# A change to a kernel

A Trainium2 kernel in raw Bass. Each change is traced through the code before it is run; then its result is given, and at the end why.

## The inputs

From the reference program:

~~~python
D_MODEL = 1024
BATCH = 1
SEQ = 256
DEPTH = 2
DEC_BATCH = 8
DEC_SEQ = 4
PAST_LEN = 1024
PAGE_SIZE = 128
HEAD_DIM = 64
ROT_DIM = HEAD_DIM // 4
ROPE_THETA = 500000.0
NORM_EPS = 1e-6
SCALE = HEAD_DIM ** -0.5
NEG_INF = -1e30
TINY = 1e-30
FORCE = 1e9
DIL_PATTERNS = ((128, 1), (512, 4), (2048, 16))
N_DIL = len(DIL_PATTERNS)
A_HEADS = 8
A_KV = 2
A_REP = A_HEADS // A_KV
A_WIDTH = A_HEADS * HEAD_DIM
A_QBLOCK = 128
B_WIDTH = D_MODEL // 2
CONV_W = 3
C_HEADS = 8
C_KV = 2
C_REP = C_HEADS // C_KV
C_WIDTH = C_HEADS * HEAD_DIM
CMP_LEN = 32
CMP_STRIDE = 16
CMP_HIDDEN = 2 * HEAD_DIM
SLC_BLOCK = 64
SLC_TOP = 16
WIN_C = 512
BAND = 128
C_QBLOCK = 64
N_NSA_ROWS = 4
N_BRANCH = 3
IN_NAMES = tuple(n for n, _ in IN_SPLITS)
IN_OFFSETS = tuple(int(v) for v in np.cumsum([w for _, w in IN_SPLITS])[:-1])
N_IN = sum(w for _, w in IN_SPLITS)
kernel_name = 'hybrid_dilated_conv_nsa_decoder_step'
~~~

The reference program's inputs, by name, type and shape:

~~~text
x_prompt: float32 [1, 256, 1024]
x_sample: float32 [8, 4, 1024]
cache_dil1_kv: float32 [2, 8, 128, 2, 2, 64]
cache_dil4_kv: float32 [2, 8, 512, 2, 2, 64]
cache_dil16_kv: float32 [2, 8, 1024, 2, 2, 64]
cache_win_kv: float32 [2, 8, 512, 2, 2, 64]
state_conv: float32 [2, 8, 2, 512]
cache_nsa_kv: float32 [2, 80, 128, 4, 2, 64]
page_table: int32 [8, 8]
norm_g: float32 [2, 1024]
w_in: float32 [2, 1024, 9752]
conv_w: float32 [2, 3, 512]
cmp_pe_k: float32 [2, 32, 64]
cmp_pe_v: float32 [2, 32, 64]
cmp_wk1: float32 [2, 2048, 128]
cmp_wk2: float32 [2, 128, 64]
cmp_wv1: float32 [2, 2048, 128]
cmp_wv2: float32 [2, 128, 64]
w_up_a: float32 [2, 512, 1024]
w_up_b: float32 [2, 512, 1024]
w_up_c: float32 [2, 512, 1024]
w_out: float32 [2, 1024, 1024]
final_norm_g: float32 [1024]
~~~

## The kernel

This version passes the check below. Parts that the changes do not touch are left out, as marked.

~~~python
import concourse.bass as bass
from concourse import mybir
import collections
import numpy as np
FP32 = mybir.dt.float32
BF16 = mybir.dt.bfloat16
I32 = mybir.dt.int32
R32 = mybir.dt.float32r
ALU = mybir.AluOpType
ACT = mybir.ActivationFunctionType
AX = mybir.AxisListType
P = 128
D_MODEL = 1024
KT = D_MODEL // P
DEPTH = 2
SEQ = 256
REQ = 8
NEW = 4
NS = REQ * NEW
T = SEQ + NS
# ... lines 21 to 27 left out
HD = 64
HALF_ROT = 8
THETA = 500000.0
KV = 2
REP = 4
HEADS = KV * REP
# ... lines 34 to 36 left out
WIDTH = 512
WT = WIDTH // P
# ... lines 39 to 48 left out
RB = REQ // HB
PARTS = (P, P, NS)
TOK0 = (0, P, 2 * P)
G_TOK = 7
KEYED = ("d1", "d4", "d16", "win", "slc")
NK = len(KEYED)
VW = NK * P
# ... lines 56 to 65 stand in the diff
S_MIX, S_WIN = D4, D4 + MIX
S_WNEW = S_WIN + WIN
S_SNEW = S_WNEW + NS
S_SLC = S_SNEW + NS
# ... lines 70 to 74 left out
    at, out = 0, {}
# ... lines 76 to 80 left out
    layer = 0
def of_layer(key, layer):
    return (Now.layer if layer is None else layer, key)
class Signal:
    def __init__(self, nc, name, keys, by=1):
        self.sem, self.by, self.name = nc.alloc_semaphore(name), by, name
        self.place = {k: i + 1 for i, k in enumerate(keys)}
        assert len(self.place) == len(keys), name
        self.raised = 0
    def inc(self, key, layer=None):
        self.raised += 1
        assert self.place[of_layer(key, layer)] == self.raised, (self.name, key)
        return self.sem, self.by
    def at(self, key, layer=None):
        return self.sem, self.by * self.place[of_layer(key, layer)]
class Ring:
# ... lines 97 to 103 left out
        self.slot, self.nth, self.fills, self.last = {}, {}, {}, {}
# ... lines 105 to 113 left out
    def buf(self, key, layer=None):
        return self.slot[of_layer(key, layer)]
    def fill(self, key, layer=None):
        return self.full[self.buf(key, layer)], self.by
    def is_full(self, key, layer=None):
        return self.full[self.buf(key, layer)], self.by * self.fills[of_layer(key, layer)]
    def release(self, key):
        k = of_layer(key, None)
        assert k not in self.released, k
        self.released.add(k)
        return self.free[self.slot[k]], 1
    def is_free(self, key):
        return self.free[self.buf(key)], self.nth[of_layer(key, None)] - 1
    def is_used(self, key, layer=None):
        return self.free[self.buf(key, layer)], self.nth[of_layer(key, layer)]
    def before(self, key):
        return self.last[of_layer(key, None)]
def wait(eng, sem_value):
    if sem_value[1] > 0:
# ... lines 133 to 139 stand in the diff
    if br == "C":
        return [("slc", "win")]
    return [A_TYPES] if qt == 0 else [A_TYPES[0:2], A_TYPES[2:3]]
# ... lines 143 to 150 left out
def steps(layer):
# ... lines 152 to 158 left out
    for i in range(len(TILES)):
        out.append(("proj", i))
        if i < 12:
# ... lines 162 to 190 stand in the diff
        step = [("feat",) + feats.pop(0)]
        return step + (splits(("feat", (n + 2) // 4), (n + 2) % 4) if n + 2 < len(FEATS) else []) + \
            ([("pages", 0)] if n == 20 else [("pages", 1), ("pages", 2)] if n == 23 else [])
    tail = lambda i: [("pturn", units[i], 1)] if i >= 0 and len(unit_turns(units[i])) > 2 else []
    blocks = {(0, 1): [("gates",)], (10, 0): [("ghid",)],
              (11, 0): [("ghidt",)], (12, 0): [("gkc",), ("gvc",)], (13, 0): [("cscore", 0)], (14, 0): [("cturn", 0)],
# ... lines 197 to 202 stand in the diff
            out += (tail(i - 2) if u[0] == "C" else []) + [("exp", u)] + next_feat() + \
                (tail(i - 2) if u[0] == "A" else []) + late + [("scale", u)]
# ... lines 205 to 212 left out
        if i >= 1:
            out.append(("pturn", units[i - 1], 0))
        if i % 2:
# ... lines 216 to 223 stand in the diff
    out += [("sscore", 0, "d4"), ("pv", units[-2])] + part(0, 0, 1, 0) + \
           [("sscore", 0, "mix"), ("cturn", 1), ("pturn", units[-1], 0)] + part(0, 0, 1, 1) + \
           [("sexp", 0, "A"), ("cpv", 1), ("pv", units[-1]), ("gateC", 1), ("sscore", 0, "win"), ("sscore", 0, "new")] + part(0, 0, 0, 0) + \
           [("sturn", 0, "d4")] + part(0, 0, 0, 1) + \
# ... lines 228 to 251 left out
    for j, (fh, i) in enumerate(items):
        if j == 0:
            continue
        for q in range(4):
# ... lines 256 to 262 left out
            if q < 2 and j == 1:
                out += [("soC", 1)] if q == 0 else [("sgateC", 1), ("osplit", 2)]
            if ahead < 6:
# ... lines 266 to 272 stand in the diff
    out = sum(starts[0:4], []) + halves(0, 0) + sum(starts[4:], []) + halves(0, 1)
    out.append((0, ("round", ("tok", 0), 2)))
    for layer in range(DEPTH):
# ... lines 276 to 285 left out
def trunk_program(nc, a, o):
    ALL = program_steps()
# ... lines 288 to 293 left out
    all_of = lambda *kinds: [(layer, s) for layer, s in ALL if s[0] in kinds]
    layered = lambda keys: [(layer, k) for layer in LAYERS for k in keys]
    place, row_end = {}, [0]
    def sb(name, shape, dt=FP32):
# ... lines 298 to 300 left out
        return nc.alloc_sbuf_tensor_at(name, shape, dt, offset=SBUF_BASE + place[name])
    def rounded(name, shape, tail="_r"):
# ... lines 303 to 305 left out
    ones = sb("ones", [P, P])
# ... lines 307 to 329 left out
    kvp = sb("kvp", [P, 4608])
# ... lines 331 to 339 left out
    g_rows = old[:, 2180:2180 + P]
    g_hid, g_hidp, g_hidt = [old[:, 2820 + 64 * i:2820 + 64 * i + 2 * KV * NCP] for i in range(3)]
# ... lines 342 to 349 stand in the diff
    mT = long[:, 0:KT * T].rearrange("p (k n) -> p k n", k=KT)
    qTC = sb("qTC", [P, REP, SEQ])
# ... lines 352 to 363 left out
    PT = sb("PT", [P, 2, 768])
    swapped = PT[:, :, :].rearrange("p s n -> p (s n)")[:, 0:REP * T].rearrange("p (r n) -> p r n", r=REP)
# ... lines 366 to 369 left out
    xg_low = rounded("kvp", [P, 4608])[:, 0:KT * T].rearrange("p (k n) -> p k n", k=KT)
    xg = short[:, 0:KT * T].rearrange("p (k n) -> p k n", k=KT)
    rnB, total = short[:, KT * T:(KT + 1) * T], short[:, (KT + 1) * T:(KT + 1) * T + 3 * P]
# ... lines 373 to 379 stand in the diff
    qTC_high = rounded("qTC", [P, 1024], "_high")
    m_low = [long_r[:, ft, :] for ft in range(KT)]
# ... lines 382 to 390 left out
    ustate = sb("ustate", [P, WT, 2 + REQ * 2])
    ustart = sb("ustart", [P, WT, REQ, 2])
# ... lines 393 to 398 stand in the diff
    kcz = sb("kcz", [P, KV, 32])
    PTc = [sb(f"PTc{hb}", [64, P]) for hb in range(HB)]
    small = sb("small", [P, 256])
    def col(at, n=1):
        return small[:, at:at + n]
    rn, eps = col(0, 3), col(3)
# ... lines 405 to 415 left out
    least, which, hitv, dropv = col(173), col(174), col(176, 16), col(192, 16)
    slcx = col(208, 3)
    sgt = sb("sgt", [P, HB, 3, HEADS])
    ps = [nc.alloc_psum_tensor(f"bank{i}", [P, 512], FP32) for i in range(8)]
    pj_keys = []
    tr_keys, sc_keys, o_keys, pt_keys = [], [], [], []
    for layer, s in ALL:
        k = s[0]
        if k in ("proj", "gc", "feat", "gkc", "gvc", "kc", "vc", "gate", "up", "down", "imp", "impsum"):
            pj_keys.append((layer, s))
        if k in ("gates", "ghid"):
# ... lines 427 to 433 stand in the diff
        if k == "score":
            sc_keys += [(layer, s + (g,)) for g in range(KV)]
# ... lines 436 to 444 left out
    TR = Ring(nc, "turn_bank", tr_keys, 2)
# ... lines 446 to 449 left out
    tr = lambda k: ps[2 + TR.buf(k)]
# ... lines 451 to 481 left out
    def place_used_by(layer, k):
        sooner = [(z, j) for z in range(layer + 1) for j in (loads if z < layer else loads[0:loads.index(k)])]
# ... lines 484 to 518 left out
    sig = lambda name, keys, by=1: Signal(nc, name, layered(keys), by)
    layer_in = sig("layer_in", ["all"], 16 * 5)
# ... lines 521 to 528 stand in the diff
    xn_split = sig("xn_split", range(KT))
    high_done = Signal(nc, "weights_rounded", all_of("round"))
    split_done = Signal(nc, "weights_split", all_of("split"))
    o_split = sig("outputs_split", list(range(3)))
    ROPED = [s[1:] for s in of("rope")]
    roped = sig("roped", ROPED)
# ... lines 535 to 547 left out
    kc_done = sig("kc_roped", ["p", 0, 1])
# ... lines 549 to 552 left out
    so_done = sig("rows_out_ready", of("soA", "soC"))
    b_ready = sig("mixer_b_ready", list(range(WT)))
# ... lines 555 to 561 stand in the diff
    first_in = [nc.alloc_semaphore(f"first_weights{q}_in") for q in range(4)]
    g_in, const_in, late_in = [nc.alloc_semaphore(n) for n in ("norm_g_in", "constants_in", "late_constants_in")]
    set_up, y_ready, y_out = [nc.alloc_semaphore(n) for n in ("set_up", "y_ready", "y_out")]
# ... lines 565 to 570 left out
        before = tanhs[i - 4]
# ... lines 572 to 581 left out
        before = PTR.before(key)
        return pt_used(*before) if before else (None, 0)
    def big_used(layer, key):
        kind = key[0]
# ... lines 586 to 597 left out
        kind, which, hb = key
# ... lines 599 to 612 left out
    CONSTS = [(rot_c[:, :], a["rot_c"]), (rot_s[:, :], a["rot_s"]), (ident[:, :], a["ident"])]
    LATE = [(page_no[:, :], a["page_table"]), (identb[:, :], a["identb"]), (masks[:, :], a["masks"]),
# ... lines 615 to 617 left out
    def page_numbers(queue, z):
        queue.wait_ge(late_in, 16 * len(LATE))
        return [{i: queue.value_load(page_no[0:1, hb * RB * PAGES + i:hb * RB * PAGES + i + 1], min_val=0,
                                     max_val=NPH - 1) for i in page_share(("cmp", 1 - z, hb), z)}
                for hb in range(HB)]
    def load_pages(queue, key, z, numbers, requests=range(RB)):
        kind, which, hb = key
        if key in page_keys[0:2]:
            queue.wait_ge(*big_used(Now.layer, split_keys[page_keys.index(key) - 2]))
        elif key == ("slc", 0, 1):
            queue.wait_ge(*big_used(Now.layer, ("kA", 1)))
        elif key == ("slc", 1, 1):
            queue.wait_ge(*pages_used(Now.layer, ("cmp", requests[0] // 2, 1)))
        else:
            queue.wait_ge(*pages_used(*PG[z].before(key)))
        for i in page_share(key, z):
            b, g = divmod(i, PAGES)
            if b in requests:
                src = a["pool"][Now.layer, bass.ds(numbers[hb][i], 1), :, which + 2 * (kind == "slc"), :]
                queue.dma_start(pgb(key)[:, b, g, :], src.rearrange("a p n -> (a p) n")).then_inc(*PG[z].fill(key))
    with nc.Block() as block:
        @block.sync
        def _(sp):
            Now.layer = 0
            def load_x(i):
                sp.dma_start(x[:, 2 * i:2 * i + 2, :], a["x"][:, 2 * i:2 * i + 2, :]).then_inc(x_in[i], 16)
            def load_first(q):
                sp.dma_start(split_part(bigb(("tok", 0)), ("tok", 0), q), split_part(a["w_tok"][0, 0], ("tok", 0), q))\
                    .then_inc(first_in[q], 16)
# ... lines 647 to 652 stand in the diff
                load_first(q)
            for dst, src in CONSTS:
                sp.dma_start(dst, src).then_inc(const_in, 16)
            for layer in LAYERS:
# ... lines 657 to 659 left out
                def copy_cache(name, b):
                    old, new = a["cache_" + name], o["kept_" + name]
                    n = old.shape[2]
                    src = old[layer, b, NEW:n, :].rearrange("n c -> (n c)").rearrange("(s e) -> s e", s=16)
                    dst = new[layer, b, 0:n - NEW, :].rearrange("n c -> (n c)").rearrange("(s e) -> s e", s=16)
                    sp.dma_start(dst, src).then_inc(copied, 16)
                for key in loads:
                    if (layer, key) == (0, ("feat", 0)):
                        numbers = page_numbers(sp, 1)
# ... lines 669 to 696 left out
                    if kind == "tok":
                        dst, src = buf[:, :], a["w_tok"][layer, key[1]]
                    elif kind == "feat":
                        dst, src = buf[:, :], a["w_feat"][layer, key[1]]
                    elif kind == "kA":
                        dst, src = buf[:, 0:RB * 896], a["k_a"][layer, key[1]]
                    elif kind == "vA":
                        dst, src = buf[:, 0:RB * 896], a["v_a"][layer, key[1]]
                    elif kind == "win":
                        dst, src = buf[:, :], a["kv_win"][layer, key[1]]
                    elif kind == "gate":
                        dst, src = buf[:, :], a["w_gate"][layer, key[1], key[2]]
                    elif kind == "up":
                        dst, src = buf, a["w_up"][layer, key[1], key[2]]
                    else:
                        dst, src = buf[:, :], a["w_out"][layer, key[1]]
                    sp.dma_start(dst, src).then_inc(*ring_of(key).fill(key))
                    if key == ("feat", 5):
                        sp.wait_ge(*SC.is_full(("score", ("A", 1, REP - 1), 1, KV - 1)))
                        sp.dma_start(long[:, :], a["w1"][layer]).then_inc(*w1_in.inc("all"))
# ... lines 717 to 722 left out
            for i in range(KT // 2):
                sp.wait_ge(y_ready, i + 1)
                sp.dma_start(o["y"][:, 2 * i:2 * i + 2, :], xnT[:, 2 * i:2 * i + 2, :]).then_inc(y_out, 16)
            sp.wait_ge(copied, 16 * DEPTH * len(copies))
# ... lines 727 to 737 stand in the diff
            n_stores, n_new = 0, 0
# ... lines 739 to 761 stand in the diff
                elif k == "pairs":
                    pool.wait_ge(*PJ.is_used(("proj", TILES.index(("cmp", 1)))))
                    n_stores += store(o["raw_rows"][layer], raw_cmp, stored)
                elif s == ("vturn", 3):
                    for j in (2, 3):
                        pool.wait_ge(*TR.is_used(("vturn", j)))
                    n_stores += store(o["values_prompt"][layer], v_prompt, stored)
                    n_new += store(o["values_new"][layer], v_new)
                elif k == "scale" and s[1][0] == "C":
                    u = s[1]
                    slot = UNITS.index(u) % 2
# ... lines 773 to 795 left out
        def _(pe):
            mm = nc.tensor.matmul
# ... lines 798 to 809 left out
            def transposes(key, parts):
                wait(pe, TR.is_free(key))
                for i, (out, in_) in enumerate(parts):
                    n = in_.shape[0]
                    last = nc.tensor.transpose(out, in_, ident[0:n, 0:n])
                last.then_inc(*TR.fill(key))
            for layer, s in ALL:
# ... lines 817 to 825 stand in the diff
                        for tt in range(3):
# ... lines 827 to 835 stand in the diff
                                  start=True, stop=True, skip_group_check=True)
                    last.then_inc(*TR.fill(s))
                elif k == "proj":
                    g, q4 = divmod(s[1], 4)
                    wait(pe, PJ.is_free(s))
                    wh, wl = parts_of(("tok", g), q4)
                    precise(pj(s)[:, 0:T], lambda c: (wh[:, c, :], wl[:, c, :]),
                            lambda c: (xg_high[:, c, :], xg_low[:, c, :]), KT, ("tok", g), q4,
                            lambda c: x_split.at(("start", c))).then_inc(*PJ.fill(s))
                elif k == "gc":
                    wait(pe, PJ.is_free(s))
# ... lines 847 to 853 left out
                    last.then_inc(*PJ.fill(s))
                elif k == "gct":
                    pe.wait_ge(*PJ.is_used(("gc",)))
                    if layer == 0:
                        pe.wait_ge(late_in, 16 * len(LATE))
                    wait(pe, TR.is_free(s))
                    for tt in range(3):
                        last = mm(tr(s)[0:PARTS[tt], 32 * tt:32 * tt + 24], gcT[:, TOK0[tt]:TOK0[tt] + PARTS[tt]],
                                  group_sum[:, :], start=True, stop=True, skip_group_check=True)
# ... lines 863 to 869 stand in the diff
                                        prod[:, TOK0[tt]:TOK0[tt] + PARTS[tt]]) for tt in range(3)])
                    else:
                        n = PARTS[j - 1]
                        transposes(s, [(tr(s)[0:n, P * i:P * (i + 1)], raw_v[:, i, TOK0[j - 1]:TOK0[j - 1] + n])
                                       for i in range(4)])
                elif k == "feat":
                    i = FEATS.index(s[1:])
                    item = ("feat", i // 4)
                    wait(pe, PJ.is_free(s))
                    q4 = i % 4
                    wh, wl = parts_of(item, q4)
                    precise(pj(s)[:, 0:T], lambda c: (wh[:, c, :], wl[:, c, :]),
                            lambda c: (xnT_high[:, c, :], xnT_low[:, c, :]), KT, item, q4).then_inc(*PJ.fill(s))
                elif k == "score":
                    _, u, j = s
# ... lines 885 to 891 stand in the diff
                        for g in range(KV):
                            rows = slice(HD * g, HD * (g + 1))
                            q = qTA[rows, A_TYPES.index(t), r, P * qt:P * (qt + 1)] if br == "A" else \
# ... lines 895 to 897 left out
                            if t == unit_types(u)[j][-1]:
                                last.then_inc(*SC.fill(s + (g,)))
                elif k == "pturn":
                    u = s[1]
                    slot = UNITS.index(u) % 2
                    pe.wait_ge(*(a_scaled if u[0] == "A" else c_scaled).at(u))
# ... lines 904 to 907 left out
                elif k == "pv":
                    u = s[1]
                    br, qt, r = u
# ... lines 911 to 1143 left out
                elif k == "gate":
                    _, fh, i, q4 = s
                    wait(pe, PJ.is_free(s))
                    wh, wl = parts_of(("gate", fh, i), q4)
                    precise(pj(s)[:, 0:T], lambda c: (wh[:, c, :], wl[:, c, :]),
                            lambda c: (xnT_high[:, c, :], xnT_low[:, c, :]), KT, ("gate", fh, i), q4)\
                        .then_inc(*PJ.fill(s))
                elif k == "up":
                    _, fh, i, q4 = s
                    pe.wait_ge(*o_split.at(i))
                    wait(pe, PJ.is_free(s))
                    wh, wl = parts_of(("up", fh, i), q4)
                    precise(pj(s)[:, 0:T], lambda c: (wh[:, c, :], wl[:, c, :]),
                            lambda c: (oT_high[i][:, c, :], oT_low[i][:, c, :]), WT, ("up", fh, i), q4)\
                        .then_inc(*PJ.fill(s))
                elif k == "down":
                    _, nh, q4 = s
                    wait(pe, PJ.is_free(s))
                    wh, wl = parts_of(("down", nh), q4)
                    precise(pj(s)[:, 0:T], lambda c: (wh[:, c, :], wl[:, c, :]),
                            lambda c: (m_high[c], m_low[c]), KT, ("down", nh), q4,
                            lambda c: merged.at((c // 4, 2, c % 4))).then_inc(*PJ.fill(s))
        @block.scalar
# ... lines 1167 to 1173 stand in the diff
                if k == "start":
                    i = s[1]
                    if i == 0:
                        f(unused[:, layer:layer + 1], eps, ACT.Sqrt)
                    if layer == 0:
                        if i == 0:
                            act.wait_ge(g_in, 16)
                        act.wait_ge(x_in[i // 2], 16)
                    else:
# ... lines 1183 to 1189 stand in the diff
                    if i >= 2:
                        act.wait_ge(*summed.at(("square", max(i - 2, 1))))
# ... lines 1192 to 1213 stand in the diff
                    j = s[1]
                    if j == 0:
                        slc = slice(VCOL["slc"], VCOL["slc"] + P)
# ... lines 1217 to 1219 left out
                        last.then_inc(*TR.release(s))
                    else:
                        f(v_prompt[:, j - 1, 0:512] if j < 3 else v_new[:, 0:512], tr(s)[0:PARTS[j - 1], :], ACT.Identity,
                          scale=rn[0:PARTS[j - 1], j - 1:j]).then_inc(*TR.release(s))
                elif k == "round":
                    item, q = s[1:]
                    if (layer, item) == (0, ("tok", 0)):
                        act.wait_ge(first_in[q], 16)
# ... lines 1228 to 1252 left out
                elif k == "feat":
                    kind, kt = s[1:]
# ... lines 1255 to 1265 left out
                elif k == "exp":
                    u = s[1]
                    slot = UNITS.index(u) % 2
                    br, qt, r = u
# ... lines 1270 to 1328 left out
                elif k == "osplit":
# ... lines 1330 to 1335 left out
                    f(oT_high[i], oT[i][:, :, :], ACT.Copy).then_inc(*o_rounded.inc(i))
                elif k == "sscore" and s[2][0:3] != "slc":
# ... lines 1338 to 1340 left out
                    f(srow[:, c0:c0 + n], sc(s)[:, 0:n], ACT.Copy).then_inc(*SC.release(s))
# ... lines 1342 to 1347 left out
                elif k == "cmpt":
                    act.wait_ge(*TR.is_full(s))
                    f(PTc[s[1]][:, :], tr(s)[0:64, 0:P], ACT.Copy).then_inc(*TR.release(s))
                elif k == "gate":
                    act.wait_ge(*PJ.is_full(s))
                    act.wait_ge(*tanh_free(s))
                    f(tanh[:, tanh_slot[s], :], pj(s)[:, 0:T], ACT.Tanh, scale=0.5).then_inc(*PJ.release(s))
        @block.vector
        def _(dve):
# ... lines 1357 to 1367 stand in the diff
                ins.then_inc(dchain, 1)
                dve.wait_ge(dchain, n_link[0])
# ... lines 1370 to 1373 left out
            def turn_pairs(part, turned):
                n = part.shape[1]
                cos, sin = (rot_n[:, z, :].unsqueeze(1).to_broadcast([P, n, T]) for z in range(2))
                link(v.stream_shuffle(turned, part, SWAP))
                v.tensor_tensor(turned, turned, sin, ALU.mult)
                link(v.tensor_tensor(part, part, cos, ALU.mult))
                return part, turned
# ... lines 1381 to 1385 left out
            for layer, s in ALL:
                Now.layer = layer
                k = s[0]
                if k == "start" and layer < DEPTH:
                    i = s[1]
                    dve.wait_ge(*x_rounded.at(s))
# ... lines 1392 to 1403 stand in the diff
                        v.tensor_copy(total[:, 0:T], squared_x[0][:, 0:T]).then_inc(*summed.inc(s))
                    else:
                        dve.wait_ge(*summed.at(("square", i - 1)))
                        v.tensor_tensor(total[:, 0:T], total[:, 0:T], squared_x[i % 2][:, 0:T], ALU.add)\
# ... lines 1408 to 1422 stand in the diff
                    dve.wait_ge(*PJ.is_full(s))
                    v.tensor_tensor(raw_cmp[:, TILES[s[1]][1], :], pj(s)[:, 0:T], rnB, ALU.mult).then_inc(*PJ.release(s))
                elif k == "norm":
# ... lines 1426 to 1428 left out
                elif k == "nlow":
                    i = s[1]
                    dve.wait_ge(*norm_rounded.at(("norm", i)))
                    v.tensor_tensor(xnT_low[:, i, :], xnT[:, i, :], xnT_high[:, i, :].bitcast(FP32), ALU.subtract)\
                        .then_inc(*xn_split.inc(i))
                elif k == "y":
                    two = slice(2 * s[1], 2 * s[1] + 2)
                    dve.wait_ge(*TR.is_full(("spread",)))
# ... lines 1437 to 1447 left out
                elif k == "osplit":
                    i = s[1]
                    dve.wait_ge(*o_rounded.at(i))
# ... lines 1451 to 1485 stand in the diff
                        dve.wait_ge(*PJ.is_used(("proj", TILES.index(("cmp", kind)))))
                    dve.wait_ge(*layer_in.at("all"))
                    for kv in range(KV):
# ... lines 1489 to 1493 left out
                elif k == "feat":
                    kind, kt = s[1:]
# ... lines 1496 to 1537 left out
                        v.scalar_tensor_tensor(oT[0 if kind == "za" else 2][:, kt, :], tn, 1.0, pj(s)[:, 0:T],
                                               ALU.add, ALU.mult).then_inc(*PJ.release(s))
                elif k == "score":
                    _, u, j = s
                    br, qt, r = u
# ... lines 1543 to 1578 left out
                elif k == "scale":
                    u = s[1]
                    br, qt, r = u
# ... lines 1582 to 1616 left out
                elif k == "hid" and s[3:] == (1, 1):
# ... lines 1618 to 1623 left out
                    last.then_inc(*PJ.release(key))
                elif k == "hid" and s[3:] == (0, 1):
# ... lines 1626 to 1637 left out
                    last.then_inc(*PJ.release(key))
# ... lines 1639 to 1641 left out
                    v.scalar_tensor_tensor(hid[kind], hidt, 1.0, hidp, ALU.add, ALU.mult)\
                        .then_inc(*hid_done.inc(s))
# ... lines 1644 to 1650 stand in the diff
                    cos, sin = (z[:, 0:min(n, 64)].unsqueeze(1).to_broadcast([P, max(n // 64, 1), min(n, 64)])
                                for z in (blk_c, blk_s))
                    link(v.stream_shuffle(turned, part, SWAP))
# ... lines 1654 to 1661 left out
                    last.then_inc(*kc_done.inc(who))
                elif k == "gates":
# ... lines 1664 to 1668 left out
                    last.then_inc(*PJ.release(s))
# ... lines 1670 to 1727 left out
                elif k in ("soA", "soC"):
# ... lines 1729 to 1747 left out
                    for j, (c, coef) in enumerate(terms):
                        src = ob(okey)[:, c:c + HD]
# ... lines 1750 to 1761 left out
                elif k in ("sgateA", "sgateC"):
# ... lines 1763 to 1765 left out
                    for par in range(2):
                        rows = slice(HD * par, HD * (par + 1))
                        src = tr(s)[rows, 0:P].rearrange("p (b z c t) -> p z c b t", b=RB, z=2, t=NEW)[:, par, :, :, :]
# ... lines 1769 to 1851 left out
    at, total = mask_at()
# ... lines 1853 to 1868 left out
    A = {}
# ... lines 1870 to 1872 left out
    at, cols = 0, {}
# ... lines 1874 to 1961 left out
        new = z[:, SEQ:].reshape(DEPTH, REQ, NEW, 2, KV, HD)
# ... lines 1963 to 1969 left out
~~~

## The check

Each version is built for the chip and then run in the instruction-level simulator with its race detector on. The run must end, and the outputs must be finite and agree with the reference within bounds. A version can fail by a data race, a semaphore race, a deadlock, NaN or inf, wrong values, a read of memory that it has not written, or a refusal by the build. The simulator fills memory that was never written with NaN and refuses most reads of bytes that still belong to an earlier tile.

## Change 1, to the kernel above

~~~diff
--- before.py
+++ after.py
@@ -56,10 +56,11 @@
 VCOL = {n: P * i for i, n in enumerate(KEYED)}
 A_TYPES = ("d1", "d4", "d16")
 FILLS_BANK = (("A", 0, REP - 1), ("A", 1, REP - 1), ("C", 1, REP - 1))
-TILES = [("v", t) for t in ("d1", "d4", "d16", "win")] + [("k", t) for t in KEYED[0:4]] + \
-        [("k", "slc"), ("cmp", 0), ("cmp", 1), ("v", "slc")] + [("q", t, r) for t in range(4) for r in range(REP)]
+TILES = [("k", t) for t in KEYED] + [("cmp", 0), ("cmp", 1)] + [("q", t, r) for t in range(4) for r in range(REP)] + \
+        [("v", t) for t in KEYED]
 V_SLC = TILES.index(("v", "slc"))
-K_FIRST, K_SLC = TILES.index(("k", "d1")), TILES.index(("k", "slc"))
+V_FIRST, K_SLC = TILES.index(("v", "d1")), TILES.index(("k", "slc"))
+RAW_AFTER = {("q", 2, 0): ("k", 0), ("q", 3, 0): ("q", 0), ("v", "d1"): ("q", 1), ("v", "slc"): ("k", 1)}
 ROPES = {TILES.index(("k", "win")): ("k", 0), K_SLC: ("k", 1)} | \
         {TILES.index(("q", t, REP - 1)): ("q", t) for t in range(4)}
 MIX = P + K16 + 3 * NS
@@ -133,7 +134,7 @@
         eng.wait_ge(*sem_value)
 def prompt_units():
     return [(br, qt, r) for br in "AC" for qt in range(2) for r in range(REP)]
-FEATS = [("zc", kt) for kt in range(WT)] + [("za", kt) for kt in range(WT)] + \
+FEATS = [("za", kt) for kt in range(WT)] + [("zc", kt) for kt in range(WT)] + \
         [(kind, kt) for kt in range(WT) for kind in ("h", "c", "b", "zb")]
 def unit_types(u):
     br, qt, _ = u
@@ -162,29 +163,25 @@
             if i + 3 < 14:
                 out.append(of_tile("round", i + 3))
             out.append(of_tile("split", i + 2))
-        root, first = (0, 1) if layer else (3, 4)
+        if layer == 0 and i < 2:
+            out += [("square", 4 * i + z) for z in range(4)]
+        root = 0 if layer else 2
         if i == root:
-            out.append(("root",))
-        elif i == first:
-            out += [("spread",), ("rots",), ("norm", 0), ("norm", 1)]
-        elif first < i < first + 3:
-            n = 2 * (i - first)
-            out += [("nlow", n - 2), ("nlow", n - 1), ("norm", n), ("norm", n + 1)]
-        elif i == first + 3:
-            out += [("nlow", 4), ("nlow", 5)]
-        elif 12 < i < 16:
-            out += [("nlow", z) for z in range(6, KT) if z == i - 8] + [("norm", z) for z in range(6, KT) if z == i - 7]
+            out += [("root",), ("rots",)]
+        elif i == root + 2:
+            out.append(("rnt",))
+        out += [("nlow", z) for z in range(KT) if z == i - 20] + [("norm", z) for z in range(KT) if z == i - 19]
         if i < 12:
             pass
         elif i < 14:
             out += tile_splits(2 * i - 10, 2 * i - 9)
         elif i + 4 < len(TILES) + 2:
             out += tile_splits(i + 4)
-        if i in ROPES and ROPES[i] != ("q", 3):
+        if i in ROPES:
             out.append(("rope",) + ROPES[i])
         if i == TILES.index(("cmp", 1)):
             out.append(("pairs",))
-    out += [("gc",)] + [("vturn", j) for j in range(4)] + [("gct",)]
+    out += [("vturn", 1), ("vturn", 2), ("gc",), ("vturn", 3), ("vturn", 0)]
     units, feats, late = prompt_units(), list(FEATS), []
     def next_feat():
         n = len(FEATS) - len(feats)
@@ -197,6 +194,8 @@
               (14, 1): [("cpv", 0), ("gateC", 0)], (15, 0): [("cscore", 1)]}
     for i, u in enumerate(units):
         out.append(("score", u, 0))
+        if i == 0:
+            out.append(("gct",))
         if len(unit_types(u)) == 2:
             out += next_feat() + tail(i - 2) + [("score", u, 1)] + late
         else:
@@ -216,8 +215,6 @@
             out += next_feat()
         if len(unit_types(u)) == 2:
             out.append(("scale", u))
-        if i < 2:
-            out.append(("rope", "q", 3, i))
         out += blocks.get((i, 1), [])
     def part(hb, kind, p, bp):
         return [("hid", hb, kind, p, bp)]
@@ -266,7 +263,7 @@
                 out += splits(("up",) + items[ahead], q2)
     return [(layer, s) for s in out]
 def start(layer, i):
-    return [(layer, ("start", i)), (layer, ("square", i))]
+    return [(layer, ("start", i))] + [(layer, ("square", i))] * (layer > 0)
 def program_steps():
     halves = lambda layer, q: [(layer, (kind, ("tok", 0), q)) for kind in ("round", "split")]
     starts = [start(0, i) for i in range(KT)]
@@ -342,8 +339,7 @@
     w_gc = sb("w_gc", [P, KT, 32])
     gct = sb("gct", [P, 3, 24])
     oT = [sb(f"oT_{m}", [P, WT, T]) for m in "abc"]
-    raw_k = [oT[1][:, 0:4, :], oT[0][:, 0:1, :]]
-    raw_q = [oT[1], oT[0], oT[1], oT[0]]
+    raw_q = [oT[0], oT[2], oT[1], oT[0]]
     raw_v = oT[2]
     qTA = long[:, 0:3 * REP * SEQ].rearrange("p (t r n) -> p t r n", t=3, r=REP)
     w1 = long[:, :].rearrange("p (k l n) -> p k l n", k=2, l=16)
@@ -373,7 +369,6 @@
     squared_x = [PT[:, i, 0:3 * P] for i in range(2)]
     diag = PT[:, 0, 3 * P:6 * P]
     rot_n = kvp[:, KT * T:(KT + 2) * T].rearrange("p (z n) -> p z n", z=2)
-    swapped_late = kvp[:, 1280:1280 + 2 * T].rearrange("p (r n) -> p r n", r=2)
     gcT = short[:, 2048 + KT * 32:2048 + KT * 32 + T]
     oT_low = [rounded(f"oT_{m}", [P, WT, T]) for m in "abc"]
     long_r, qTC_r = rounded("long", [P, 14, T]), rounded("qTC", [P, 2, T])
@@ -393,6 +388,7 @@
     conv_w = sb("conv_w", [P, WT, 3])
     tanh = sb("tanh", [P, 4, T])
     prod = sb("prod", [P, T])
+    raw_k = [oT[1][:, 0:4, :], prod[:, :].unsqueeze(1)]
     w2 = sb("w2", [P, 2, HD])
     pe_c = sb("pe_c", [P, 2, 16])
     pe_b = sb("pe_b", [P, 2])
@@ -427,7 +423,7 @@
             pj_keys.append((layer, s))
         if k == "hid" and s[4] == 0:
             pj_keys.append((layer, s[0:4]))
-        if k in ("root", "spread", "vturn", "gct", "ghidt", "cturn", "cmpt", "sturn", "sgateA", "sgateC"):
+        if k in ("root", "rnt", "spread", "vturn", "gct", "ghidt", "cturn", "cmpt", "sturn", "sgateA", "sgateC"):
             tr_keys.append((layer, s))
         if k == "pturn":
             tr_keys += [(layer, s[0:2] + (j,)) for j in turns_in(*s[1:])]
@@ -521,8 +517,8 @@
     w1_in = sig("w1_in", ["all"], 16)
     x_rounded = Signal(nc, "x_rounded", all_of("start"))
     x_split = Signal(nc, "x_split", [z for z in all_of("start") if z[0] < DEPTH])
-    squared = Signal(nc, "squared", [z for z in all_of("square") if z[0] or z[1][1] == KT - 1])
-    summed = Signal(nc, "squares_summed", [z for z in all_of("square") if z[1][1] < KT - 1])
+    squared = Signal(nc, "squared", all_of("square"))
+    summed = Signal(nc, "squares_summed", [z for z in all_of("square") if z != (DEPTH, ("square", KT - 1))])
     inverted = Signal(nc, "norm_factor_ready", all_of("root"))
     normed = sig("normed", of("norm"))
     norm_rounded = sig("norm_rounded", of("norm"))
@@ -555,7 +551,7 @@
     o_rounded = sig("outputs_rounded", list(range(3)))
     merged = sig("merged", [s[1:] for s in of("up") if s[2]])
     pv_done = sig("values_weighted", [s for s in of("pv", "spv") if s[-1] not in FILLS_BANK + ("slc1",)])
-    dchain, pchain = nc.alloc_semaphore("dve_link"), nc.alloc_semaphore("pool_link")
+    dchain = nc.alloc_semaphore("dve_link")
     stored, stored_new = nc.alloc_semaphore("prompt_stored"), nc.alloc_semaphore("new_stored")
     copied = nc.alloc_semaphore("caches_copied")
     x_in = [nc.alloc_semaphore(f"x{i}_in") for i in range(KT // 2)]
@@ -647,6 +643,7 @@
             load_x(0)
             load_x(1)
             load_first(0)
+            sp.wait_ge(x_in[1], 16)
             load_x(2)
             load_x(3)
             for q in range(1, 4):
@@ -727,11 +724,10 @@
             sp.wait_ge(y_out, 16 * (KT // 2))
         @block.gpsimd
         def _(pool):
-            n_link = [0]
-            def link(ins):
-                n_link[0] += 1
-                ins.then_inc(pchain, 1)
-                pool.wait_ge(pchain, n_link[0])
+            pool.wait_ge(first_in[3], 16)
+            for dst, src in LATE:
+                pool.dma_start(dst, src).then_inc(late_in, 16)
+            numbers = page_numbers(pool, 0)
             def store(dst, src, done=stored_new):
                 pool.dma_start(dst, src).then_inc(done, 16)
                 return 1
@@ -739,23 +735,7 @@
             for layer, s in ALL:
                 Now.layer = layer
                 k = s[0]
-                if k == "square" and layer == 0:
-                    i = s[1]
-                    pool.wait_ge(x_in[i // 2], 16)
-                    own = total[:, 0:T] if i == 0 else squared_x[i % 2][:, 0:T]
-                    done = nc.gpsimd.tensor_tensor(own, x[:, i, :], x[:, i, :], ALU.mult)
-                    if i == 0:
-                        done.then_inc(*summed.inc(s))
-                    elif i < KT - 1:
-                        link(done)
-                        pool.wait_ge(*summed.at(("square", i - 1)))
-                        nc.gpsimd.tensor_tensor(total[:, 0:T], total[:, 0:T], own, ALU.add).then_inc(*summed.inc(s))
-                    else:
-                        done.then_inc(*squared.inc(s))
-                        for dst, src in LATE:
-                            pool.dma_start(dst, src).then_inc(late_in, 16)
-                        numbers = page_numbers(pool, 0)
-                elif s == ("rope", "k", 1):
+                if s == ("rope", "k", 1):
                     pool.wait_ge(*roped.at(("k", 1)))
                     n_stores += store(o["keys_prompt"][layer], kT[:, :, :], stored)
                     n_new += store(o["keys_new"][layer], kTn[:, :, :])
@@ -817,9 +797,13 @@
                 Now.layer = layer
                 k = s[0]
                 if k == "root":
+                    pe.wait_ge(set_up, 4)
+                    wait(pe, TR.is_free(s))
+                    if layer < DEPTH:
+                        pe.wait_ge(*summed.at(("square", KT - 1)))
+                        mm(tr(s)[:, 0:T], ones[:, :], total[:, 0:T], start=True, stop=True).then_inc(*TR.fill(s))
+                        continue
                     pe.wait_ge(*summed.at(("square", KT - 2)))
-                    pe.wait_ge(set_up, 6)
-                    wait(pe, TR.is_free(s))
                     for n, part in enumerate((total, squared_x[(KT - 1) % 2])):
                         if n:
                             pe.wait_ge(*squared.at(("square", KT - 1)))
@@ -827,9 +811,13 @@
                             last = mm(tr(s)[:, tt:tt + 1], part[:, P * tt:P * (tt + 1)], ones[:, 0:1],
                                       start=(n == 0 and tt == 0), stop=(n == 1), skip_group_check=True)
                     last.then_inc(*TR.fill(s))
+                elif k == "rnt":
+                    pe.wait_ge(*inverted.at(("root",)))
+                    pe.wait_ge(const_in, 16 * len(CONSTS))
+                    transposes(s, [(tr(s)[0:PARTS[tt], tt:tt + 1], rnB[0:1, TOK0[tt]:TOK0[tt] + PARTS[tt]])
+                                   for tt in range(3)])
                 elif k == "spread":
                     pe.wait_ge(*inverted.at(("root",)))
-                    pe.wait_ge(const_in, 16 * len(CONSTS))
                     wait(pe, TR.is_free(s))
                     for tt, n in enumerate(PARTS):
                         last = mm(tr(s)[:, P * tt:P * tt + n], ones[0:n, :], diag[0:n, P * tt:P * tt + n],
@@ -863,7 +851,7 @@
                     last.then_inc(*TR.fill(s))
                 elif k == "vturn":
                     j = s[1]
-                    for i in [V_SLC] if j == 0 else range(2, 4):
+                    for i in [V_SLC] if j == 0 else range(V_FIRST + 2, V_FIRST + 4):
                         pe.wait_ge(*PJ.is_used(("proj", i)))
                     if j == 0:
                         transposes(s, [(tr(s)[0:PARTS[tt], P * tt:P * (tt + 1)],
@@ -885,7 +873,7 @@
                     br, qt, r = u
                     nk = P * (qt + 1)
                     if r == 0 and j == 0:
-                        pe.wait_ge(*roped.at(("q", 2) if br == "A" else ("q", 3, 1)))
+                        pe.wait_ge(*roped.at(("q", 2 if br == "A" else 3)))
                     for g in range(KV):
                         wait(pe, SC.is_free(s + (g,)))
                     for i, t in enumerate(unit_types(u)[j]):
@@ -1167,7 +1155,7 @@
         def _(act):
             f = nc.scalar.activation
             act.dma_start(gT[:, :, :], a["norm_g"]).then_inc(g_in, 16)
-            act.wait_ge(set_up, 6)
+            act.wait_ge(set_up, 4)
             for layer, s in ALL:
                 Now.layer = layer
                 k = s[0]
@@ -1183,7 +1171,7 @@
                         act.wait_ge(*PJ.is_used(("down", i // 4, i % 4), layer - 1))
                     f(xg_high[:, i, :] if layer < DEPTH else xg[:, i, :], x[:, i, :], ACT.Identity,
                       scale=gT[:, layer, i:i + 1]).then_inc(*x_rounded.inc(s))
-                elif k == "square" and layer:
+                elif k == "square":
                     i = s[1]
                     if layer == DEPTH:
                         act.wait_ge(*PJ.is_used(("down", i // 4, i % 4), layer - 1))
@@ -1192,22 +1180,23 @@
                     f(squared_x[i % 2][:, 0:T], x[:, i, :], ACT.Square).then_inc(*squared.inc(s))
                 elif k == "root":
                     act.wait_ge(*TR.is_full(s))
-                    f(rn, tr(s)[:, 0:3], ACT.Sqrt, bias=eps, scale=1.0 / D_MODEL).then_inc(*TR.release(s))
-                elif k == "spread" and layer < DEPTH:
+                    dst, src = (rnB, tr(s)[:, 0:T]) if layer < DEPTH else (rn, tr(s)[:, 0:3])
+                    f(dst, src, ACT.Sqrt, bias=eps, scale=1.0 / D_MODEL).then_inc(*TR.release(s))
+                elif k == "rnt":
                     act.wait_ge(*TR.is_full(s))
-                    f(rnB, tr(s)[:, 0:T], ACT.Copy).then_inc(*TR.release(s))
+                    f(rn[:, 0:2], tr(s)[:, 0:2], ACT.Copy)
+                    f(rn[0:NS, 2:3], tr(s)[0:NS, 2:3], ACT.Copy).then_inc(*TR.release(s))
                 elif k == "norm":
                     act.wait_ge(*normed.at(s))
                     f(xnT_high[:, s[1], :], xnT[:, s[1], :], ACT.Copy).then_inc(*norm_rounded.inc(s))
                 elif k == "proj" and TILES[s[1]][0] != "cmp":
                     i = s[1]
-                    g, q4 = divmod(i, 4)
                     act.wait_ge(*PJ.is_full(s))
                     kind = TILES[i][0]
-                    if kind == "q" and q4 == 0:
-                        act.wait_ge(*roped.at((("k", 0), ("k", 1), ("q", 0), ("q", 1))[g - 3]))
-                    dst = raw_q[g - 3][:, q4, :] if kind == "q" else prod[:, :] if i == V_SLC else \
-                        raw_v[:, q4, :] if kind == "v" else raw_k[i // K_SLC][:, q4, :]
+                    if TILES[i] in RAW_AFTER:
+                        act.wait_ge(*roped.at(RAW_AFTER[TILES[i]]))
+                    dst = raw_q[TILES[i][1]][:, TILES[i][2], :] if kind == "q" else raw_k[i // K_SLC][:, i % K_SLC, :] \
+                        if kind == "k" else prod[:, :] if i == V_SLC else raw_v[:, i - V_FIRST, :]
                     f(dst, pj(s)[:, 0:T], ACT.Copy, scale=SCALE if kind == "q" else 1.0).then_inc(*PJ.release(s))
                 elif k == "vturn":
                     act.wait_ge(*TR.is_full(s))
@@ -1357,11 +1346,9 @@
             v = nc.vector
             v.memset(eps, EPS).then_inc(set_up, 1)
             v.memset(ones[:, :], 1.0).then_inc(set_up, 1)
-            v.memset(total[:, T:3 * P], 1.0).then_inc(set_up, 1)
-            v.memset(squared_x[1][:, T:3 * P], 0.0).then_inc(set_up, 1)
             v.memset(qblk[:, :, :, :], 0.0).then_inc(set_up, 1)
             v.memset(kcz[:, :, :], 0.0).then_inc(set_up, 1)
-            dve.wait_ge(set_up, 6)
+            dve.wait_ge(set_up, 4)
             n_link = [0]
             def link(ins):
                 n_link[0] += 1
@@ -1392,12 +1379,12 @@
                     v.scalar_tensor_tensor(xg_low[:, i, :], x[:, i, :], gT[:, layer, i:i + 1],
                                            xg_high[:, i, :].bitcast(FP32), ALU.mult, ALU.subtract)\
                         .then_inc(*x_split.inc(s))
-                elif k == "square" and layer:
+                elif k == "square":
                     i = s[1]
-                    if i == 0:
+                    if layer == DEPTH and i == 0:
                         v.memset(total[:, T:3 * P], 1.0)
                         v.memset(squared_x[1][:, T:3 * P], 0.0)
-                    if i == KT - 1:
+                    if (layer, i) == (DEPTH, KT - 1):
                         continue
                     dve.wait_ge(*squared.at(s))
                     if i == 0:
@@ -1408,15 +1395,18 @@
                             .then_inc(*summed.inc(s))
                 elif k == "root":
                     dve.wait_ge(*TR.is_used(s))
+                    if layer < DEPTH:
+                        v.reciprocal(rnB, rnB).then_inc(*inverted.inc(s))
+                        dve.wait_ge(*inverted.at(s))
+                        continue
                     link(v.reciprocal(rn, rn))
-                    if layer == 0:
-                        dve.wait_ge(const_in, 16 * len(CONSTS))
                     for tt, n in enumerate(PARTS):
                         last = v.tensor_scalar(diag[0:n, P * tt:P * tt + n], ident[0:n, 0:n], rn[0:n, tt:tt + 1], None,
                                                ALU.mult)
                     last.then_inc(*inverted.inc(s))
                 elif k == "rots":
-                    dve.wait_ge(*TR.is_used(("spread",)))
+                    if layer == 0:
+                        dve.wait_ge(const_in, 16 * len(CONSTS))
                     v.tensor_tensor(rot_n[:, 0, :], rot_c[:, :], rnB, ALU.mult)
                     link(v.tensor_tensor(rot_n[:, 1, :], rot_s[:, :], rnB, ALU.mult))
                 elif k == "proj" and TILES[s[1]][0] == "cmp":
@@ -1451,35 +1441,27 @@
                     v.tensor_tensor(oT_low[i][:, :, :], oT[i][:, :, :], oT_high[i].bitcast(FP32), ALU.subtract)\
                         .then_inc(*o_split.inc(i))
                 elif k == "rope":
-                    kind, t = s[1:3]
+                    kind, t = s[1:]
                     i = next(j for j in ROPES if ROPES[j] == (kind, t))
-                    g = i // 4
-                    for j in range(max(4 * g, i - 1), i + 1):
+                    for j in {max(i - 1, 0), i}:
                         dve.wait_ge(*PJ.is_used(("proj", j)))
-                    sooner = ROPED[ROPED.index(s[1:]) - 1]
                     if s[1:] != ROPED[0]:
-                        dve.wait_ge(*roped.at(sooner))
-                    if (kind, t) == ("q", 3):
-                        reps = slice(2 * s[3], 2 * s[3] + 2)
-                        part, turned = turn_pairs(raw_q[t][:, reps, :], swapped_late)
-                    elif kind == "q":
-                        reps = slice(0, REP)
-                        part, turned = turn_pairs(raw_q[t][:, reps, :], swapped[:, reps, :])
-                    else:
-                        part, turned = turn_pairs(raw_k[t], swapped[:, 0:raw_k[t].shape[1], :])
+                        dve.wait_ge(*roped.at(ROPED[ROPED.index(s[1:]) - 1]))
+                    source = raw_q[t][:, :, :] if kind == "q" else raw_k[t]
+                    part, turned = turn_pairs(source, swapped[:, 0:source.shape[1], :])
                     if kind == "k":
                         types = slice(4 * t, min(4 * t + 4, NK))
                         v.tensor_tensor(kT[:, types, :], part[:, :, 0:SEQ], turned[:, :, 0:SEQ], ALU.add)
                         last = v.tensor_tensor(kTn[:, types, :], part[:, :, SEQ:T], turned[:, :, SEQ:T], ALU.add)
                     else:
-                        dst = qTA[:, t, :, :] if t < 3 else qTC[:, reps, :]
+                        dst = qTA[:, t, :, :] if t < 3 else qTC[:, :, :]
                         v.tensor_tensor(dst, part[:, :, 0:SEQ], turned[:, :, 0:SEQ], ALU.add)
                         for kv in range(KV):
                             rows = slice(HD * kv, HD * (kv + 1))
                             new, new_turned = (z[rows, :, SEQ:T].rearrange("p r (b t) -> p b r t", b=REQ)
                                                for z in (part, turned))
                             out = qblk[rows, t, :, :].rearrange("p h (b k r t) -> p (h b) k r t", b=RB, k=KV, r=REP)
-                            last = v.tensor_tensor(out[:, :, kv, reps, :], new, new_turned, ALU.add)
+                            last = v.tensor_tensor(out[:, :, kv, :, :], new, new_turned, ALU.add)
                     last.then_inc(*roped.inc(s[1:]))
                 elif k == "pairs":
                     for kind in range(2):
@@ -1644,7 +1626,7 @@
                 elif k in ("gkc", "kc"):
                     who = "p" if k == "gkc" else s[1]
                     dve.wait_ge(*PJ.is_used(s))
-                    dve.wait_ge(*(roped.at(("q", 3, 1)) if who == "p" else kc_done.at("p" if who == 0 else 0)))
+                    dve.wait_ge(*(roped.at(("q", 3)) if who == "p" else kc_done.at("p" if who == 0 else 0)))
                     n = NCP if k == "gkc" else 256
                     part, turned = kcr[:, 0:n], kct[:, 0:n]
                     by_block = lambda z: z.rearrange("p (b n) -> p b n", n=min(n, 64))
~~~

### Trace

1. Hunks in the diff's order.
 - TILES becomes k x5 (0-4), cmp (5, 6), q x16 (7-22), v x5 (23-27). V_FIRST=23, V_SLC=27, K_SLC=4. RAW_AFTER is new.
 - FEATS puts za before zc.
 - steps: layer 0 squares move into tiles 0 and 1. root and rots come at tile 0 or 2, rnt two tiles later. norm runs at tiles 19-26, nlow at 20-27. The tail is vturn 1, vturn 2, gc, vturn 3, vturn 0, and gct follows the first score.
 - The split q3 rope is gone, and start() drops layer 0 squares.
 - raw_q is oT 0, 2, 1, 0. raw_k[1] is prod. swapped_late is gone.
 - TR keys gain rnt. squared and summed get wider key lists. pchain is gone.
 - SP waits on x_in[1]. Pool loads LATE after first_in[3] and loses its squares.
 - PE root gets a ones-matmul into 288 columns, and rnt transposes rnB. vturn waits use V_FIRST. score waits on q 3.
 - ACT: set_up 4, squares on layer 0, root into rnB, rnt into rn, RAW_AFTER waits.
 - DVE: four set_up memsets, layer 0 sums, reciprocal of rnB, rots, one-piece ropes, gkc wait.

2. set_up. The increments left are eps, ones, qblk and kcz, which makes 4. DVE, PE and ACT wait for 4. The dropped memsets covered `total[:, T:3*P]` and `squared_x[1][:, T:3*P]`. The new root reads only `total[:, 0:T]` below DEPTH, and at DEPTH both memsets are issued at i == 0. No unwritten tail is read.

3. Layer 0 squares. ACT start(0,i) has already waited on `x_in[i // 2]` for all eight tiles. Square 0 and square 1 write squared_x[0] and [1]. At i=2 and i=3 ACT waits for `summed.at(("square", 1))`, and at i=7 for square 5, so each buffer has been read before reuse. DVE copies square 0 into total and adds 1 to 7, each after summed i-1. The list of summed omits only (DEPTH, square 7), and DVE skips exactly that one, so counts and keys agree. PE root waits for square 7.

4. root, rnt and rots. The matmul output is 288 fp32, inside one 2 KiB bank. ACT writes Sqrt to rnB and releases. DVE waits is_used, inverts in place, increments inverted and waits for it before rots. rnt takes rnB[0:1, 128] against ident[0:1, 0:1] into [128, 1], and the last part is 32 rows. It waits for inverted and for const_in, so ident is present. Three start flags in one bank clear bits and not data, as the Trainium skill's PSUM page says, and nothing accumulates here. ACT copies rn[:, 0:2] and 32 rows of column 2, so the never-written rows of column 2 are not touched. rots waits for const_in on layer 0.

5. Raw buffers. Could a projection overwrite a source before its rope?
 - k 0-3 go to oT[1], and q2 reuses it after `("k", 0)`.
 - q0 goes to oT[0], and q3 reuses it after `("q", 0)`.
 - q1 goes to oT[2], and v d1 reuses it after `("q", 1)`.
 - k slc goes to prod: i=4 gives 4//4=1 and 4%4=0. v slc reuses prod after `("k", 1)`.
 The indices for v are i-23 = 0..3. Each reuse is closed by RAW_AFTER.

6. Rope waits. For k 1, {3, 4} is waited; for q 0, {9, 10}. ACT evicts these in order, and both PJ slots are covered. swapped shares PT with squared_x, but DVE reaches the first rope after root's is_used, which follows the last sum.

7. gcT starts at 2048 + 256 = 2304 in short, and rnB starts at 8·288 = 2304, the same bytes. Could gc's eviction destroy rnB too early? gc follows tile 27. The last norm, norm 7, is at tile 26, and ACT waits on `normed.at(s)` for it; DVE is in order as well. rnt is far earlier. The eviction line of gc is left out, but either engine is past the last printed reader.

8. vturn on PE. The waits for vturn 1-3 name proj 25 and 26, one per PJ slot, so v tiles 23-26 are evicted. vturn 0 waits for proj 27. The transposes have their sources.

9. vturn on Pool. The code is not in the diff: `elif s == ("vturn", 3):` loops `for j in (2, 3): pool.wait_ge(*TR.is_used(("vturn", j)))`, then stores all of `v_prompt` and `v_new`. What fills those tensors? vturn 1 and 2 write `v_prompt[:, j - 1, 0:512]` and vturn 3 writes `v_new[:, 0:512]`. The columns of `slc = slice(VCOL["slc"], VCOL["slc"] + P)`, 512 to 640, are filled by the j == 0 branch. Its store lines are left out, but the printed slice and the release leave it the only maker of the slc values.

10. Old order: 0, 1, 2, 3. With two TR slots these alternate a, b, a, b. Waiting for vturn 2 and 3 demands the second release on each slot, so the releases of 0 and 1 are included.

11. New order: 1, 2, 3, 0, with gc holding no TR key. The slots run a, b, a, b. is_used(2) asks for the first of these on b, and is_used(3) for the second on a. vturn 0 is the second on b, one count higher than the count waited for. Pool can therefore issue both stores right after ACT releases vturn 3, while ACT still has vturn 0's evictions into columns 512-640 ahead of it.

12. Does another Pool wait close it? The branches before it are rope k 1 and pairs, which wait on roped and on PJ of tile 6, both far earlier. In the Pool code shown, nothing from vturn 0 is awaited before those two stores. A DMA waits on no semaphore itself, as the Trainium skill's DMA page says; only the issuing queue does. So the DMA read and ACT's write of the slc columns are unordered, on both layers. If the DMA wins on layer 0 it reads unwritten bytes; if it loses, the values are right but the access is still unordered.

13. Remaining places. Pool's LATE wait on first_in[3] and SP's wait on x_in[1] hang only on DMAs already issued or to be issued by SP without Pool, so no cycle forms. score and gkc name ("q", 3), which is in ROPED. za writes oT[0] on DVE after rope q3 on DVE. zc now comes later than before against PE's reads of raw_v.

14. Weighing: norm factor, squares, ropes and buffers close. The moved vturn 0 leaves the values stores without a wait for the slc columns. That lack of order holds on every schedule, whereas stale or NaN bytes depend on timing. The forecast is a data race between the Pool-issued store of v_prompt (and v_new) and ACT's vturn 0 writes.

Verdict before the run: it fails with a data race (chance of passing: 6 in 100).

### Result

The version failed with a data race.

~~~text
RaceCondition: Single-core race (core 0)
READ(kvp_79) without proper synchronization with prior op WRITE(kvp_79) which is Activation instruction #90, but this READ is only synchronized with Activation instructions through #89. The current op is SDMA packets on SWDGE queue 0 (qPoolDynamic) engines 0,1,2,3,4,5,6,7,8,9,10,11,12,13,14,15 (#17 on engine 0).
Prior Instruction I-11998 : ACT Activation wait:S[turn_bank1_full]>=3 out=[dt.float32@kvp_79_set+512:[[4608, 128], [1, 128]]] in=[dt.float32@bank3_set:[[512, 128], [1, 128]], 0, dt.float32@small_120_set:[[256, 128], [1, 1]], 0] func=ActivationFunctionType.Identity 
Current Instruction I-2469 :  PL DMACopy wait:S[turn_bank0_free]>=3 out=[dt.float32@out_values_prompt_set:[[1280, 128], [1, 1280]]] in=[dt.float32@kvp_79_set:[[4608, 128], [1, 1280]]] queue=qPoolDynamic mode=Copy oob_is_err=True cce_op=AluOpType.bypass single_packet=False ant_dge_precooked=False  update:S[prompt_stored]+=16
~~~

## Trying a fix

Step 11 of the trace found this. The reported read is `out_values_prompt` on qPoolDynamic, with `turn_bank0_free` >= 3, the release of vturn 3. Activation #90, which waits for `turn_bank1_full` >= 3, is vturn 0 writing `kvp_79+512`; the read is ordered only through #89.

~~~diff
--- before.py
+++ after.py
@@ -744,5 +744,5 @@
                     n_stores += store(o["raw_rows"][layer], raw_cmp, stored)
                 elif s == ("vturn", 3):
-                    for j in (2, 3):
+                    for j in (3, 0):
                         pool.wait_ge(*TR.is_used(("vturn", j)))
                     n_stores += store(o["values_prompt"][layer], v_prompt, stored)
~~~

The last two turns, 3 and 0, lie on opposite slots, so their counts include the releases of 1 and 2 on both layers. Both value stores then follow every eviction. Pool waits earlier in its own program than vturn 0 stands, but no printed step up to vturn 0 needs Pool again, so a deadlock is unlikely. Store counts stay. The remaining risk is a second fault hidden by this one, such as reuse of PT after the later q3 rope, whose consumers are partly left out. Chance of passing: 80 in 100.

The patched version passed the check.

The pass confirms in the simulator that waiting for vturn 3 and 0 closes the race and brings no deadlock; the patched version was not run on a chip. The patch cures the fault. The two stores now follow vturn 0's copies, and the new turn order stays. No hidden fault appeared, so the doubt about PT, which rested partly on left-out lines, is gone for this check.

## Why change 1 failed

The stores read whole buffers that several turns fill, so their waits must cover the copies of every one of those turns. In the printed Ring code `is_used` asks for a count on one slot only, and a release on the other slot adds nothing to that count.

Before the change vturn 0 came first of the turns in the tail, so the later releases awaited on both slots covered it.

A chip could be harmed (not run): the DMA page says SDMA engines do not wait on semaphores, only the issuing sequencer does, so the store can read the slc columns too early.

The trace in hindsight. The trace's forecast of a data race was right. Steps 9 to 12 decided it. Step 9 inferred from the printed slice and the release, with the store lines left out, that the j == 0 branch fills columns 512 to 640 of `v_prompt`; the message confirms this.

Step 12 is false in "on layer 0 it reads unwritten bytes". The message puts `v_prompt` at column 0 of kvp, and `xg_low` is a view of "kvp" over `0:KT * T`, columns 0 to 2303. The slc columns of `v_prompt` therefore already hold `xg_low` data, so an early read of them is stale. Step 14's "stale or NaN bytes" carries the same slip for `v_prompt`; the place of `v_new` is in lines left out.

The `v_new` store of step 14 lacked the same wait; the message does not name it, and the patched version orders it too. The pass also settles, for the simulator, the closed doubts on gcT, the raw buffers and the squares.

To carry over. When steps that fill parts of one buffer are reordered, find every consumer on another queue that waits for only some of those steps, and recount per ring slot whether its waits still cover every step that fills what it reads.
